# A change to a kernel

A Trainium2 kernel in raw Bass. Each change is traced through the code before it is run; then its result is given, and at the end why.

## The inputs

From the reference program:

~~~python
D_MODEL = 1024
BATCH = 1
SEQ = 512
DEPTH = 1
CTX_LEN = 256
GRID_W = 64
D_MIX = D_MODEL
D_ATTN = D_MIX // 2
D_CONV = D_MIX - D_ATTN
HEAD_DIM = 64
N_Q_HEADS = D_ATTN // HEAD_DIM
N_KV_HEADS = 2
GROUP = N_Q_HEADS // N_KV_HEADS
ROPE_AXIS_DIM = HEAD_DIM // 2
ROPE_THETA = 10000.0
Q_BLOCK = 128
CONV_WIDTH = 31
CONV_PAD = (CONV_WIDTH - 1) // 2
EPS = 1e-6
Q_LO, Q_HI = 0, D_ATTN
K_LO, K_HI = Q_HI, Q_HI + N_KV_HEADS * HEAD_DIM
V_LO, V_HI = K_HI, K_HI + N_KV_HEADS * HEAD_DIM
ZA_LO, ZA_HI = V_HI, V_HI + D_ATTN
GLU_LO, GLU_HI = ZA_HI, ZA_HI + 2 * D_CONV
ZC_LO, ZC_HI = GLU_HI, GLU_HI + D_CONV
D_IN = ZC_HI
DEPTH_2 = 2
BLOCK_Q = 128
LN_EPS = 1e-5
N_SB_HEADS = D_MODEL // (2 * HEAD_DIM)
N_DSA_HEADS = D_MODEL // (2 * HEAD_DIM)
N_IDX_HEADS = 4
IDX_DIM = 64
DSA_TOPK_MAX = 256
N_DIFF_HEADS = D_MODEL // (2 * HEAD_DIM)
DIFF_DIM = HEAD_DIM
D_FF = ((-(-8 * D_MODEL // 3)) + 255) // 256 * 256
SB_W = N_SB_HEADS * HEAD_DIM
DSA_W = N_DSA_HEADS * HEAD_DIM
def setup_inputs(seed=0):
    out = dict(first_inputs(seed))
    for name, value in second_inputs(seed + 1).items():
        if name != "x":
            out[name + "_2"] = value
    return out
def setup_inputs(seed=0):
    import zlib
    import numpy as np
    out = dict(_drawn_inputs(seed))
    spreads = {}
    factors = {'ctx': 3.462,
     'b_mod': 3.222,
     'norm_w': 3.027,
     'q_norm_w': 8.0,
     'k_norm_w': 8.0,
     'conv_b': 7.337,
     'conv_ln_w': 4.039,
     'conv_ln_b': 8.0,
     'b_pw': 6.151,
     'b_mod_2': 3.605,
     'lam_q1_2': 5.914,
     'lam_k1_2': 4.616,
     'lam_q2_2': 4.326,
     'lam_k2_2': 8.0,
     'subln_g_2': 23.225}
    for name, (base, spread) in spreads.items():
        noise = np.random.default_rng([zlib.crc32(name.encode()), seed]).standard_normal(out[name].shape)
        drawn = base * np.exp(spread * noise) if base else spread * noise
        out[name] = jnp.asarray(drawn.astype(out[name].dtype))
    for name, factor in factors.items():
        out[name] = (out[name] * factor).astype(out[name].dtype)
    return out
~~~

## The kernel

This version passes the check below. Parts that the changes do not touch are left out, as marked.

~~~python
from contextlib import ExitStack
import numpy as np
import concourse.bass as bass
from concourse import mybir
ALU = mybir.AluOpType
ACT = mybir.ActivationFunctionType
AX = mybir.AxisListType
F32 = mybir.dt.float32
F32R = mybir.dt.float32r
BF16 = mybir.dt.bfloat16
I32 = mybir.dt.int32
P = 128
SEQ, CTX, D = 512, 256, 1024
TT, CT, KT = SEQ // P, CTX // P, D // P
# ... lines 15 to 45 left out
EVEN_COLS = ((2048, 452), (1536, 512), (0, 512), (512, 512), (1024, 512))
# ... lines 47 to 59 left out
U_LN = (36, 44, 52)
# ... lines 61 to 106 left out
def program(nc, t, out):
    ctx = ExitStack()
    with ctx:
# ... lines 110 to 113 left out
        xT = sb("xT", [P, KT, SEQ])
        with ExitStack() as o:
            sqd, spd = [o.enter_context(nc.sbuf_tensor(n, [P, KT, SEQ], F32)) for n in ("sqd", "spd")]
        uH = sb("uH", [P, KT, SEQ], F32R)
        uL = sb("uL", [P, KT, SEQ], F32R)
        wraw = sb("wraw", [P, 2, KT * WCOL])
        whi = sb("whi", [P, 2, KT * WCOL], F32R)
        wlo = sb("wlo", [P, 2, KT * WCOL], F32R)
        mraw = sb("mraw", [P, 2, 2, GW])
        cols = sb("cols", [P, NCOL])
        cpad = sb("cpad", [P, KT, 32])
# ... lines 125 to 133 left out
        onesD = sb("onesD", [P, P])
# ... lines 135 to 142 left out
        ps = ctx.enter_context(nc.psum_tensor("ps", [P, 8, 512], F32))
        acc, X, modp = ps[:, 0:4, :], ps[:, 4:7, :], ps[:, 7, :]
        wT = [[w[:, s, :].rearrange("p (k n) -> p k n", k=KT) for s in range(2)] for w in (wraw, whi, wlo)]
        wT4 = [[w[:, s, 0:4 * WCOL].rearrange("p (k n) -> p k n", k=4) for s in range(2)] for w in (wraw, whi, wlo)]
        wide = [[w[:, s, :].rearrange("p (k n) -> p k n", k=4) for s in range(2)] for w in (wraw, whi, wlo)]
        pair = [acc[:, 2 * p:2 * p + 2, :].rearrange("p a n -> p (a n)") for p in range(2)]
# ... lines 149 to 165 left out
        hi_done, lo_done, chunk_done = sem("hi_done"), sem("lo_done"), sem("chunk_done")
# ... lines 167 to 171 left out
        u_tmp, u_hi, u_lo = sem("u_tmp"), sem("u_hi"), sem("u_lo")
# ... lines 173 to 190 left out
        ln_pre, ln_m4, ln_sh, ln_pair, ln_six, ln_row, ln_v, ln_far, half_done = [sem(n) for n in (
            "ln_pre", "ln_m4", "ln_sh", "ln_pair", "ln_six", "ln_row", "ln_v", "ln_far", "half_done")]
# ... lines 193 to 195 left out
        odd_tile, odd_vrp, ob_rd, osq_rd, osum_rd, fac_rd, fo_last, even_tile, ixq_rd = [sem(n) for n in (
            "odd_tile", "odd_vrp", "ob_rd", "osq_rd", "osum_rd", "fac_rd", "fo_last", "even_tile", "ixq_rd")]
# ... lines 198 to 221 left out
        ucH = s1("ucH", [P, KT, CTX], F32R)
        ucL = s1("ucL", [P, KT, CTX], F32R)
# ... lines 224 to 257 left out
        sqs, = overlay([("sqs", [P, KT + 4, SEQ], F32)])
# ... lines 259 to 349 left out
        def square(L, x):
            return sqd[:, x] if L % 2 else sqs[:, x]
        def spare(L, i):
            return spd[:, (4, 7, 5, 6)[i]] if L % 2 else sqs[:, KT + i]
# ... lines 354 to 356 left out
        def msum_after(k):
            g, kp = divmod(k, 4)
# ... lines 359 to 363 left out
        def sums_bank(g):
            return acc[:, g, :] if g < 4 else (X[:, 2, :] if g == 8 else modp)
        block = ctx.enter_context(nc.Block())
        @block.sync
        def _(sp):
            def load_chunk(n):
# ... lines 370 to 377 left out
                dst = wT4[0] if n in N_POINT else (wide[0] if N_PW <= n < NC1 else wT[0])
# ... lines 379 to 425 left out
            def up_loads(l):
# ... lines 427 to 430 left out
                with sp.Fori(0, 10) as i:
                    for e, w in ((0, "w_gate_2"), (1, "w_up_2")):
                        p = (N_UP[l] + e) % 2
                        sp.wait_ge(lo_done, 2 * i + (N_UP[l] + e + 1))
                        sp.dma_start(wT[0][p], t[w][l][:, bass.ds(i * WCOL + WCOL, WCOL)]
# ... lines 436 to 445 left out
            for n in range(N_DN[0], N_UP[1]):
                load_chunk(n + 2)
                if n == N_ODD:
                    sp.wait_ge(chunk_done, N_ODD)
# ... lines 450 to 465 left out
        def _(pool):
# ... lines 467 to 475 left out
            g.memset(onesD[:], 1.0 / D)
# ... lines 477 to 487 left out
            def sum_tick(kp, slot, before, i=None):
# ... lines 489 to 496 left out
                else:
                    for kk in range(2):
                        g.tensor_tensor(msum[:], msum[:], w[:, kk], ALU.add).then_inc(msum_rd, 1)
                        pool.wait_ge(msum_rd, at(v + 2 + kk))
# ... lines 501 to 503 left out
            for i in range(4):
                half, e = (slice(HD, P), 0) if i % 2 == 0 else (slice(0, HD), 1)
# ... lines 506 to 514 left out
            for i in range(8):
                w, sl, e = (uH, uL)[i // 2 % 2], i // 4, i % 2
                half = slice(HD, P) if e == 0 else slice(0, HD)
                pool.wait_ge(chunk_done, NC1 + 9 + sl)
                g.memset(w[half, 4 * sl + 1 + e].bitcast(F32), 0.0).then_inc(zero_rd, 1)
            def far_half(L, a):
                q, d = [square(L, x) for x in range(7)], spare(L, 0)
# ... lines 522 to 534 left out
                g.tensor_tensor(q[0], q[0], q[6], ALU.add).then_inc(ln_six, 1)
# ... lines 536 to 584 left out
        def _(pe):
# ... lines 586 to 596 left out
            def tick(g, kp):
# ... lines 598 to 606 left out
                for kk in range(2):
                    for j in range(4):
                        last = mm(sums_bank(g)[32 * j:32 * j + 32, 0:P], cpad[:, 2 * kp + kk, :],
                                  tick_slot(k)[:, kk, j * P:j * P + P],
                                  start=(kp == 0 and kk == 0), stop=(kp == 3 and kk == 1))
# ... lines 612 to 653 left out
            def product(n, a, nk, u0, xh, xl, w_hi, w_lo, turn=None, k0=0, first=True, done=True, ready=u_lo, near=None, ends=None, mid=None):
# ... lines 655 to 662 left out
                for i, (m, k) in enumerate(steps):
                    o = acc[:, 2 * (a % 2) + m, :]
# ... lines 665 to 678 left out
                last.then_inc(chunk_done, 1)
            def by_token(o, n, nt, xh, xl, ncol=WCOL, turn=None, u0=None):
                steps = [(tt, k) for tt in range(nt) for k in range(KT)]
                if u0 is not None:
                    steps = [(tt, k) for k in range(KT) for tt in range(nt)]
                for i, (tt, k) in enumerate(steps):
                    if i == KT and turn is not None:
                        turn_group(turn)
                    if u0 is not None and tt == 0:
                        pe.wait_ge(u_lo, u0 + k + 1)
                    h, l = whi_v[n % 2][:, k, 0:ncol], wlo_v[n % 2][:, k, 0:ncol]
                    oo = o[:, tt * WCOL:tt * WCOL + ncol]
                    xs = slice(tt * P, tt * P + P)
                    mm(oo, xh[:, k, xs], h, start=(k == 0 and (u0 is None or tt % 2 == 0)), stop=False,
                       skip_group_check=u0 is not None)
                    mm(oo, xh[:, k, xs], l, start=False, stop=False, skip_group_check=u0 is not None)
                    last = mm(oo, xl[:, k, xs], h, start=False, stop=(k == KT - 1), skip_group_check=u0 is not None)
                return last
            whi_v, wlo_v = wT[1], wT[2]
# ... lines 698 to 724 left out
            for n in range(N_PW):
                turn = TURN_AT.get(n)
                if N_Q <= n <= N_KV:
                    pe.wait_ge(lo_done, n + 1)
                    acc_gone(pe, n - 2)
                    if n == N_KV:
                        pe.wait_ge(u_lo, U_UC + 8)
                        pe.wait_ge(u_tmp, 16)
                        by_token(X[:, 0, :], n, CT, ucH, ucL)
                    by_token(pair[n % 2], n, TT, uH, uL, turn=turn).then_inc(chunk_done, 1)
                else:
                    product(n, n, KT, U_U if n == 0 else None, uH, uL, wT[1], wT[2], turn, mid=middle(n))
# ... lines 737 to 743 left out
            def scores(p):
# ... lines 745 to 749 left out
                ql, half = slice(qt * P, qt * P + P), [slice(0, HD), slice(HD, P)]
# ... lines 751 to 792 left out
            for j in range(4):
                last = mm(acc[:, 0, :], onesD[:], cy[:, j], start=(j == 0), stop=(j == 3))
# ... lines 795 to 800 left out
            for j in range(4):
                pe.wait_ge(csq_rd, j + 1)
                last = mm(acc[:, 3, :], onesD[:], sgt[:, j % 2], start=(j == 0), stop=(j == 3))
                last.then_inc(cvar, 1)
            def out_half(n):
                b, half = N_HALF[n]
                pe.wait_ge(lo_done, n + 1)
                h_, l_ = wide[1][n % 2], wide[2][n % 2]
                steps = [(m, k) for k in range(4) for m in range(4)] if n < NC1 - 1 else [(m, k) for m in range(4) for k in range(4)]
                for i, (m, k) in enumerate(steps):
                    if half == 0 and m == 0:
                        pe.wait_ge(u_lo, (U_AT, U_CV)[b] + k + 1)
                    if n == N_PW and i == 3:
                        pe.wait_ge(crs, 1)
                    o, ms, x = ps[:, 4 * half + m, :], slice(m * P, m * P + P), 4 * b + k
                    mm(o, h_[:, k, ms], uH[:, x], start=(b == 0 and k == 0), stop=False)
                    mm(o, h_[:, k, ms], uL[:, x], start=False, stop=False)
                    last = mm(o, l_[:, k, ms], uH[:, x], start=False, stop=(b == 1 and k == 3))
                    if n == NC1 - 1 and k == 3 and m < 3:
                        last.then_inc(out_tile, 1)
                last.then_inc(chunk_done, 1)
            def pointwise(n):
# ... lines 823 to 825 left out
                h_, l_ = wT4[1][n % 2], wT4[2][n % 2]
                for m, k in [(m, k) for k in range(4) for m in range(2)] if c == 0 else [(m, k) for m in range(2) for k in range(4)]:
                    if c == 0 and m == 0:
                        pe.wait_ge(u_lo, U_Y + k + 1)
                    o, ms = ps[:, 4 + 2 * c + m, :], slice(m * P, m * P + P)
                    mm(o, h_[:, k, ms], yH[:, k], start=(k == 0), stop=False)
                    mm(o, h_[:, k, ms], yL[:, k], start=False, stop=False)
                    last = mm(o, l_[:, k, ms], yH[:, k], start=False, stop=(k == 3))
                    if c == 1 and m == 0 and k == 3:
                        last.then_inc(out_tile, 1)
                last.then_inc(chunk_done, 1)
# ... lines 837 to 842 left out
            def even_half(n):
                p, b = divmod(n - NC1, 2)
                w_ = EVEN_COLS[p][1]
                pe.wait_ge(lo_done, n + 1)
                h_, l_ = wide[1][n % 2], wide[2][n % 2]
# ... lines 848 to 850 left out
                for s_ in range(16):
                    tt, k = (s_ % 4, s_ // 4) if p == 0 else (s_ // 4, s_ % 4)
                    if p == 0 and tt == 0:
                        pe.wait_ge(u_lo, U_B2 + 4 * b + k + 1)
                    if p and b == 0 and k == 0:
                        even_out(pe, p - 1, (tt,))
                    o, xs, kk = acc[:, tt, 0:w_], slice(tt * P, tt * P + P), 4 * b + k
                    mm(o, uH[:, kk, xs], h_[:, k, 0:w_], start=(kk == 0), stop=False)
                    mm(o, uH[:, kk, xs], l_[:, k, 0:w_], start=False, stop=False)
                    last = mm(o, uL[:, kk, xs], h_[:, k, 0:w_], start=False, stop=(kk == KT - 1))
                    if kk == KT - 1 and tt < 3:
                        last.then_inc(even_tile, 1)
                    if s_ == 15:
                        last.then_inc(chunk_done, 1)
                    yield
            def even_stream():
                for n in range(NC1, NC1 + 10):
                    yield from even_half(n)
# ... lines 869 to 877 left out
            def index_scores(i):
# ... lines 879 to 881 left out
                o, w = X[:, i % 3, 0:(q + 1) * P], slice(0, (q + 1) * P)
# ... lines 883 to 915 left out
            def sb_scores(h):
# ... lines 917 to 921 left out
                for kt in range(4):
                    w = SEQ - kt * P
                    o = z[:, ZOFF[kt]:ZOFF[kt] + w]
                    ks, qs = slice(kt * P, kt * P + P), slice(kt * P, SEQ)
                    mm(o, uH[:, sl + 1 + e, ks], uH[:, sl, qs], start=(kt != 3), stop=False, skip_group_check=True)
                    mm(o, uH[:, sl + 1 + e, ks], uL[:, sl, qs], start=False, stop=False, skip_group_check=True)
                    mm(o, uL[:, sl + 1 + e, ks], uH[:, sl, qs], start=False, stop=False, skip_group_check=True)
                    last = mm(o[:, 0:P], identB[:], smask[:], start=False, stop=True, skip_group_check=True)
                last.then_inc(z_rd, 1)
            def sb_suffix(h):
                z, s_ = region(h), spt[:, h % 2]
                pe.wait_ge(sp_rd, h + 1)
                for kt in range(4):
                    for k2 in range(kt, 4):
                        w = SEQ - k2 * P
                        o0 = ZOFF[kt] + (k2 - kt) * P
                        last = mm(z[:, o0:o0 + w], negtri[:] if k2 == kt else negone[:], s_[:, ZOFF[k2]:ZOFF[k2] + w],
# ... lines 939 to 976 left out
                sb_suffix(h)
                if h in (1, 3):
                    sb_job(h + 3)
                if h == 5:
                    dsa_job(8)
                if h >= 1:
                    sb_values(h - 1)
                if h + 2 < NH:
                    sb_scores(h + 2)
                if h in SB_TURN:
                    pe.wait_ge(job_lo, h + 4)
                    turn_group(SB_TURN[h])
                if h in (1, 3):
                    sb_job(h + 4)
                if h == 5:
                    dsa_job(9)
            def dsa_scores(i):
                h, q = i // 4, i % 4
                w = (q + 1) * P
                if i % 8 == 0:
                    pe.wait_ge(job_lo, 8 + 2 + h // 2)
                if i >= 3:
                    pe.wait_ge(dp_rd, i - 2)
                o, sl = ps[:, 4 + i % 3, 0:w], 4 * ((h // 2) % 2)
                q_h, q_l = uH[:, sl, q * P:q * P + P], uL[:, sl, q * P:q * P + P]
                k_h, k_l = uH[:, 1 + h % 2, 0:w], uL[:, 1 + h % 2, 0:w]
                mm(o, q_h, k_h, start=True, stop=False)
                mm(o, q_h, k_l, start=False, stop=False)
                mm(o, q_l, k_h, start=False, stop=False)
                mm(o, identB[:], cmask[:] if q == 0 else Mk[:, q - 1, 0:w], start=False, stop=True).then_inc(ds_rd, 1)
            def dsa_turn(i):
                q = i % 4
                pe.wait_ge(dp_rd, i + 1)
                if i >= 2:
                    pe.wait_ge(dpt_rd[i % 2], i // 2)
                for c in range(q + 1):
                    last = tr(ps[:, i % 2, c * P:c * P + P], ptd[:, i % 2, c * P:c * P + P], ident[:])
                last.then_inc(dt_rd, 1)
            def dsa_values(i):
                h, q = i // 4, i % 4
                pe.wait_ge(dpt_rd[i % 2], i // 2 + 1)
                if q == 0 and h >= 2:
                    pe.wait_ge(do_rd, h - 1)
                for c in range(q + 1):
                    last = mm(ps[:, 2 + 5 * (h % 2), q * HD:q * HD + HD], ptdT[:, i % 2, c * P:c * P + P],
                              T0[:, c, DSV:DSV + HD], start=(c == 0), stop=(c == q))
                last.then_inc(dpv_rd, 1)
            pe.wait_ge(wgt_rd, NH - 1)
            dsa_scores(0)
            pe.wait_ge(msk_rd, 3)
            dsa_scores(1)
            sb_values(NH - 1)
            pe.wait_ge(so_rd, NH)
            for i in range(NS):
                dsa_turn(i)
                if i in DSA_JOB:
                    dsa_job(9 + DSA_JOB[i])
                if i + 2 < NS:
                    dsa_scores(i + 2)
                if i >= 1:
                    dsa_values(i - 1)
                if i in DSA_TURN:
                    pe.wait_ge(job_lo, 10 + sum(at < i for at in DSA_JOB))
                    turn_group(DSA_TURN[i])
            dsa_values(NS - 1)
            def mixer_out(l, src):
                for k in range(KT):
                    if k >= 3:
                        pe.wait_ge(ao_lo, 8 * l + k - 2)
                    if l and k < KT - 1:
                        pe.wait_ge(fo_rd, k + 1)
                    elif l:
                        pe.wait_ge(fo_last, 1)
                    for tt in range(TT):
                        last = tr(X[:, k % 3, tt * P:tt * P + P], src[:, tt, k * P:k * P + P], ident[:])
                    last.then_inc(aoT, 1)
            def near_mean(L):
                pe.wait_ge(ln_pre, L + 1)
                mm(X[:, 0, :], onesD[:], spare(L, 3), start=True, stop=True).then_inc(ln_m4, 1)
            def moments(L, a):
# ... lines 1057 to 1066 stand in the diff
                for j in range(4):
                    n = n0 + j
                    turn = OUT_TURN.get(j) if l == 0 else None
                    product(n, use_of(n), KT, 8 * l if not j else None, uH, uL, wT[1], wT[2], turn, ready=ao_lo,
                            near=L if j == 2 else None, ends=L if j == 3 else None)
                moments(L, use_of(n0 + 3))
            pe.wait_ge(do_rd, NH)
            mixer_out(0, T0)
            out_product(0, 0, NC1 + 10)
            def feed_forward(l):
                n0, a0 = N_UP[l], use_of(N_UP[l])
                with pe.Fori(0, 11) as i:
                    for e in range(2):
                        p = (n0 + e) % 2
# ... lines 1081 to 1099 stand in the diff
                for j in range(4):
                    a = A_DN[l] + j
                    for c in range(3):
                        n = N_DN[l] + 3 * j + c
                        if j == 0:
                            pe.wait_ge(h_lo, 11 * l + min(11, 4 * c + 4) + 1)
                        product(n, a, min(8, 22 - 8 * c), None, hH, hL, wT[1], wT[2], None, 8 * c, c == 0, c == 2,
                                near=2 * l + 1 if j == 2 and c == 0 else None,
                                ends=2 * l + 1 if j == 3 and c == 2 else None)
                moments(2 * l + 1, A_DN[l] + 3)
            feed_forward(0)
            def odd_half(n):
                p, b = divmod(n - N_ODD, 2)
                pe.wait_ge(lo_done, n + 1)
                h_, l_ = wide[1][n % 2], wide[2][n % 2]
# ... lines 1115 to 1125 stand in the diff
                    mm(o, uH[:, kk, xs], l_[:, k], start=False, stop=False)
                    last = mm(o, uL[:, kk, xs], h_[:, k], start=False, stop=(kk == KT - 1))
                    if kk == KT - 1 and tt < 3:
                        last.then_inc(odd_tile, 1)
                    if s_ == 15:
                        last.then_inc(chunk_done, 1)
                    yield
            def diff_job(h, e, bank):
                r = h // 2
                if bank == 3:
                    odd_out(pe, 5, (3,))
                    pe.wait_ge(job_lo, 13 + 2 * h + e)
                pe.wait_ge(odd_rp, sum(TT - len(TURN_DVE[i]) for i in range(r + 1)))
                pe.wait_ge(odd_vrp, sum(len(TURN_DVE[i]) for i in range(r + 1)))
                c0 = D + 512 * (r % 2) + 256 * e + P * (h % 2)
                for tt in range(TT):
                    last = tr(ps[:, bank, tt * P:tt * P + P], T1[:, tt, c0:c0 + P], ident[:])
                last.then_inc(jobT, 1)
            def diff_scores(i):
                h, q = i // 4, ROWS[i % 4]
                w = (q + 1) * P
                if i % 4 == 0:
                    pe.wait_ge(job_lo, 13 + 2 * h + 2)
                if i > TAIL:
                    pe.wait_ge(fp_rd, i - 1)
                elif i >= 1:
                    pe.wait_ge(fp_rd, i)
                if i == TAIL:
                    odd_out(pe, 5, range(2))
                qs = slice(q * P, q * P + P)
                half = [slice(0, HD), slice(HD, P)]
                o = [ps[:, s_bank(i) + c, 0:w] for c in range(2)]
                for c in range(2):
                    mm(o[c], qkH[half[c], h % 2, 0, qs], qkH[half[c], h % 2, 1, 0:w], start=True, stop=False)
                for c in range(2):
                    mm(o[c], qkH[half[c], h % 2, 0, qs], qkL[half[c], h % 2, 1, 0:w], start=False, stop=False)
                for c in range(2):
                    mm(o[c], qkL[half[c], h % 2, 0, qs], qkH[half[c], h % 2, 1, 0:w], start=False, stop=False)
                for c in range(2):
                    last = mm(o[c][:, q * P:w], identB[:], cmask[:], start=False, stop=True)
                last.then_inc(fs_rd, 1)
            def diff_turn(i):
                pe.wait_ge(fa_rd, i + 1)
                if i >= 1 and i - 1 in JOB_SLOT and p_bank(i) == j_bank(i - 1):
                    h, e = JOB_SLOT[i - 1]
                    pe.wait_ge(job_lo, 13 + 2 * h + e + 1)
                if i == TAIL:
                    odd_out(pe, 5, (2,))
                for c in range(ROWS[i % 4] + 1):
                    last = tr(ps[:, p_bank(i), c * P:c * P + P], pdf[:, i % 2, 0, c * P:c * P + P], ident[:])
                last.then_inc(ft_rd, 1)
            def diff_values(i):
                h, q = i // 4, ROWS[i % 4]
                pe.wait_ge(fpt_rd[i % 2], i // 2 + 1)
                if i in (0, 16):
                    odd_out(pe, 1 if i == 0 else 5, range(4))
                if i % 4 == 0 and h >= 1:
                    pe.wait_ge(ob_rd, h)
                for c in range(q + 1):
                    last = mm(ps[:, 7, q * P:q * P + P], pdT[:, i % 2, c * P:c * P + P],
                              T1[:, c, 2 * D + h * P:2 * D + h * P + P], start=(c == 0), stop=(c == q))
                last.then_inc(fpv_rd, 1)
            def odd_stream():
                for n in range(N_ODD, N_ODD + 12):
                    yield from odd_half(n)
            halves = odd_stream()
            def more(count):
                for _ in range(count):
                    next(halves)
            more(BEFORE - 11)
            pe.wait_ge(mod_rd, 30)
            diff_job(0, 0, 6)
            diff_job(0, 1, 7)
            more(6)
            diff_scores(0)
            more(5)
            diff_turn(0)
            for i in range(NS):
                for j in ahead(i):
                    if j < NS:
# ... lines 1206 to 1222 left out
            for k in range(KT):
# ... lines 1224 to 1229 left out
        def _(act):
# ... lines 1231 to 1243 left out
            def split_high(n):
                slot_full(act, n)
                if n >= 2:
                    act.wait_ge(chunk_done, n - 1)
# ... lines 1248 to 1255 left out
            def high(i, dst):
                act.wait_ge(u_tmp, i + 1)
                A(dst, tmp[:, i % 2, 0:dst.shape[-1]], ACT.Copy).then_inc(u_hi, 1)
# ... lines 1259 to 1286 left out
            for n in range(N_PW):
# ... lines 1288 to 1292 left out
                act.wait_ge(chunk_done, n + 1)
                if n in N_GLU:
                    if n == N_GLU[1]:
                        acc_gone(act, N_GLU[0] + 1)
                    A(sgt[:], acc[:, 2 * (n % 2):2 * (n % 2) + 2, :], ACT.Sigmoid).then_inc(acc_read[n % 2], 2)
# ... lines 1298 to 1313 left out
                elif n >= N_ZA:
                    m = 2 * (n - N_ZA)
                    A(sz[:, m:m + 2, :], acc[:, 2 * (n % 2):2 * (n % 2) + 2, :], ACT.Silu)\
# ... lines 1317 to 1355 left out
            A(utp[:, 0, 0:SEQ], acc[:, 3, :], ACT.Ln, scale=2.0, bias=eps1).then_inc(crs, 1)
# ... lines 1357 to 1360 left out
            for j in range(4):
                i = U_Y + j
                act.wait_ge(ct_rd, j + 1)
                act.wait_ge(u_lo, i - 1)
# ... lines 1365 to 1370 left out
            for n in range(N_PW, NC1):
                act.wait_ge(chunk_done, n + 1)
# ... lines 1373 to 1387 left out
            def even_tile_out(p, tt):
                if tt < 3:
                    act.wait_ge(even_tile, 3 * p + tt + 1)
                else:
                    act.wait_ge(chunk_done, NC1 + 2 * p + 2)
                c0, w = EVEN_COLS[p]
                A(T0[:, tt, c0:c0 + w], acc[:, tt, 0:w], ACT.Copy).then_inc(acc_read[0], 1)
            def even_high(e):
                act.wait_ge(chunk_done, NC1 + e + 1)
# ... lines 1397 to 1424 left out
            act.wait_ge(chunk_done, NC1 + 9)
# ... lines 1426 to 1434 left out
            def sb_high(j):
                p = j // 2
                if j in (0, 2):
                    act.wait_ge(chunk_done, NC1 + 9 + p)
# ... lines 1439 to 1502 left out
            def mixer_high(l, ks=range(KT)):
# ... lines 1504 to 1506 left out
            def squares(L, a, xs):
                for x in xs:
# ... lines 1509 to 1512 left out
                    A(square(L, x), xT[:, x], ACT.Square).then_inc(ln_sq, 1)
# ... lines 1514 to 1519 left out
            def out_steps(L, n0):
                for j in range(4):
# ... lines 1522 to 1526 left out
                    act.wait_ge(chunk_done, n0 + j + 1)
# ... lines 1528 to 1530 left out
            def norm(L, n):
# ... lines 1532 to 1536 left out
                if L < 3:
                    for x in range(8):
                        i = U_LN[L] + x
                        act.wait_ge(u_tmp, i + 1)
                        A(uH[:, x], tmp[:, i % 2], ACT.Identity, bias=fcol[:, L, 1, x:x + 1]).then_inc(u_hi, 1)
                        if x == 2:
                            act.wait_ge(chunk_done, n - 1)
# ... lines 1544 to 1552 left out
            def feed_forward(l):
                n0, a0 = N_UP[l], use_of(N_UP[l])
                with act.Fori(0, 11) as i:
                    act.wait_ge(chunk_done, 2 * i + (n0 + 1))
                    act.wait_ge(h_lo, i + (11 * l + 1))
                    A(tmp[:, :, :], acc[:, 2 * (a0 % 2):2 * (a0 % 2) + 2, :], ACT.Silu).then_inc(acc_read[a0 % 2], 2)
# ... lines 1559 to 1561 left out
                    act.wait_ge(chunk_done, 2 * i + (n0 + 2))
# ... lines 1563 to 1568 left out
                for n in range(N_DN[l], N_DN[l] + 12):
# ... lines 1570 to 1575 left out
                    act.wait_ge(chunk_done, n + 1)
# ... lines 1577 to 1584 left out
            def odd_tile_out(p, tt):
                if tt < 3:
                    act.wait_ge(odd_tile, 3 * p + tt + 1)
                else:
                    act.wait_ge(chunk_done, N_ODD + 2 * p + 2)
# ... lines 1590 to 1596 left out
                A(T1[:, tt, c0:c0 + 512], acc[:, tt, :], ACT.Copy).then_inc(acc_read[0], 1)
            def odd_high(e):
                act.wait_ge(chunk_done, N_ODD + e + 1)
# ... lines 1600 to 1684 left out
        def _(dve):
# ... lines 1686 to 1705 left out
            def low(i, dst, hi):
                dve.wait_ge(u_hi, i + 1)
                V.tensor_tensor(dst, tmp[:, i % 2, 0:dst.shape[-1]], hi.bitcast(F32), ALU.subtract).then_inc(u_lo, 1)
# ... lines 1709 to 1725 left out
            def modulate(i):
                f, c, w = i + 8, i // 8, SEQ if i < 8 else CTX
                dve.wait_ge(xjob, f + 1)
                if i >= 2:
                    dve.wait_ge(u_lo, i - 1)
                V.tensor_scalar(tmp[:, i % 2, 0:w], X[:, f % 3, 0:w], (scS, scC)[c][:, i % 8:i % 8 + 1],
                                mod1[:, i % 8, c:c + 1], ALU.mult, ALU.add).then_inc(u_tmp, 1)
            for i in range(8):
                modulate(i)
                if i >= 1:
                    low(i - 1, uL[:, i - 1], uH[:, i - 1])
            low(7, uL[:, 7], uH[:, 7])
# ... lines 1738 to 1748 left out
            def turn_query(tt):
                v = qtok[:, tt].rearrange("p (h d) -> p h d", d=HD)
                dve.wait_ge(u_lo, U_UC + 8)
# ... lines 1752 to 1791 left out
            for n in range(N_PW):
# ... lines 1793 to 1801 left out
                if n - 1 in N_GLU:
                    j = N_GLU.index(n - 1)
                    dve.wait_ge(chunk_done, n + 1)
                    acc_gone(dve, n - 1)
                    V.tensor_tensor(utp[:, 2 * j:2 * j + 2, PAD:PAD + SEQ], acc[:, 2 * (n % 2):2 * (n % 2) + 2, :],
                                    sgt[:], ALU.mult).then_inc(acc_read[n % 2], 2)
                elif N_Q <= n < N_KV:
                    c0 = WCOL * (n - N_Q)
                    dve.wait_ge(chunk_done, n + 1)
                    V.tensor_copy(qtok[:, 2:4, c0:c0 + WCOL], pair[n % 2][:, 512:1024].rearrange("p (t n) -> p t n", t=2))\
                        .then_inc(acc_read[n % 2], 1)
                elif n == N_KV:
                    dve.wait_ge(chunk_done, n + 1)
# ... lines 1815 to 1829 left out
                if n == N_KV:
                    dve.wait_ge(qrs_rd, 1)
                    dve.wait_ge(u_lo, U_UC + 8)
# ... lines 1833 to 1880 left out
            for j in range(4):
                V.scalar_tensor_tensor(cy[:, j], acc[:, 0, :], -2.0, cy[:, j], ALU.mult, ALU.add).then_inc(cd_rd, 1)
            def attended(j):
                dve.wait_ge(oT, j + 1)
                dve.wait_ge(u_lo, U_AT + j - 1)
                V.tensor_tensor(tmp[:, j % 2], oTp[j], sz[:, j], ALU.mult).then_inc(u_tmp, 1)
            def centred(j):
                V.tensor_tensor(cy[:, j], cy[:, j], utp[:, 0, 0:SEQ], ALU.mult).then_inc(ct_rd, 1)
            attended(0)
            attended(1)
            for j in range(2):
                low(U_AT + j, uL[:, j], uH[:, j])
                attended(j + 2)
            dve.wait_ge(crs, 2)
            centred(0)
            low(U_AT + 2, uL[:, 2], uH[:, 2])
            centred(1)
            low(U_AT + 3, uL[:, 3], uH[:, 3])
            centred(2)
            centred(3)
            for j in range(4):
                low(U_Y + j, yL[:, j], yH[:, j])
            def rope_angles():
# ... lines 1904 to 1906 left out
                ang, kk, red = [tmp[:, 0, i * P:i * P + P] for i in range(3)]
# ... lines 1908 to 1910 left out
                for i, (turn, shift) in enumerate(((0.25, float(np.pi / 2)), (0.0, 0.0))):
                    link(V.tensor_scalar(kk, ang, float(1 / (2 * np.pi)), turn, ALU.mult, ALU.add))
                    link(V.tensor_scalar(kk, kk, ROUND, None, ALU.add))
                    link(V.tensor_scalar(kk, kk, -ROUND, None, ALU.add))
                    link(V.scalar_tensor_tensor(red, kk, -PI2[0], ang, ALU.mult, ALU.add))
                    link(V.scalar_tensor_tensor(red, kk, -PI2[1], red, ALU.mult, ALU.add))
                    link(V.scalar_tensor_tensor(red, kk, -PI2[2], red, ALU.mult, ALU.add))
# ... lines 1918 to 1933 left out
            def sum_group(g_):
                for kt in range(KT):
# ... lines 1936 to 1938 left out
            def convolved(j):
                dve.wait_ge(u_lo, U_CV + j - 1)
# ... lines 1941 to 1946 left out
            def scaled(i, x, sc, sh):
                dve.wait_ge(u_lo, i - 1)
# ... lines 1949 to 1951 left out
            def turned_low(x):
                low(U_B2 + x, uL[:, x], uH[:, x])
            dve.wait_ge(chunk_done, N_PW + 1)
            split_low(N_PW + 2)
            dve.wait_ge(chunk_done, N_PW + 2)
# ... lines 1957 to 1959 left out
            low(U_CV, uL[:, 4], uH[:, 4])
            dve.wait_ge(out_tile, 1)
            convolved(2)
            low(U_CV + 1, uL[:, 5], uH[:, 5])
            dve.wait_ge(chunk_done, N_PW + 3)
            convolved(3)
            low(U_CV + 2, uL[:, 6], uH[:, 6])
            low(U_CV + 3, uL[:, 7], uH[:, 7])
# ... lines 1968 to 1971 left out
            dve.wait_ge(chunk_done, N_PW + 4)
# ... lines 1973 to 1977 left out
            dve.wait_ge(chunk_done, N_PW + 5)
# ... lines 1979 to 1990 left out
            dve.wait_ge(chunk_done, NC1)
# ... lines 1992 to 2018 left out
            def even_tile_out(p, tt):
                if tt < 3:
                    dve.wait_ge(even_tile, 3 * p + tt + 1)
                else:
                    dve.wait_ge(chunk_done, NC1 + 2 * p + 2)
                c0, w = EVEN_COLS[p]
                V.tensor_copy(T0[:, tt, c0:c0 + w], acc[:, tt, 0:w]).then_inc(acc_read[1], 1)
# ... lines 2026 to 2092 left out
            for p in range(4):
# ... lines 2094 to 2124 left out
                if p == 0:
                    for kt in range(4, KT):
# ... lines 2127 to 2136 left out
                if p == 2:
                    turn_rest()
                    for kt in range(4, KT):
# ... lines 2140 to 2145 left out
            def job_low(j, sl, bank, keys):
                dve.wait_ge(job_hi, j + 1)
                if keys:
                    V.tensor_tensor(uL[0:HD, sl + 1], ps[0:HD, bank, :], uH[0:HD, sl + 1].bitcast(F32), ALU.subtract)
                    V.tensor_tensor(uL[HD:P, sl + 2], ps[HD:P, bank, :], uH[HD:P, sl + 2].bitcast(F32),
                                    ALU.subtract).then_inc(job_lo, 1)
                else:
                    V.scalar_tensor_tensor(uL[:, sl], ps[:, bank, :], 0.125, uH[:, sl].bitcast(F32),
# ... lines 2154 to 2237 left out
            sum_step(17, 7)
            dsa_out(NH - 1)
            def mixer_low(l, ks=range(KT)):
                for k in ks:
                    dve.wait_ge(ao_hi, 8 * l + k + 1)
                    V.tensor_tensor(uL[:, k], X[:, k % 3, :], uH[:, k].bitcast(F32), ALU.subtract).then_inc(ao_lo, 1)
            def fold(L):
                l = L // 2
                gain = cols[:, (VLMG, VLFG)[L % 2] + 8 * l:(VLMG, VLFG)[L % 2] + 8 * l + 8]
                bias = cols[:, (VLMB, VLFB)[L % 2] + 8 * l:(VLMB, VLFB)[L % 2] + 8 * l + 8]
                f = [fcol[:, L, i] for i in range(4)]
                if L < 3:
                    sc_, sh = (mod(l, 4), mod(l, 3)) if L % 2 == 0 else (mod(1, 1), mod(1, 0))
                    link(V.scalar_tensor_tensor(f[0], sc_, 1.0, gain, ALU.add, ALU.mult))
                    link(V.scalar_tensor_tensor(f[1], sc_, 1.0, bias, ALU.add, ALU.mult))
                    link(V.tensor_tensor(f[1], f[1], sh, ALU.add))
                a = ALPHA if L < 3 else 1.0
                link(V.tensor_scalar(f[2], gain, a, None, ALU.mult))
                link(V.tensor_scalar(f[3], bias, a, None, ALU.mult))
            def add_out(L, n, j, a):
                if j < 3:
                    dve.wait_ge(chunk_done, n + 1)
                else:
                    dve.wait_ge(half_done, L + 1)
                for m in range(2):
                    x = 2 * j + m
                    if x == 7:
                        dve.wait_ge(chunk_done, n + 1)
                    V.scalar_tensor_tensor(xT[:, x], acc[:, 2 * (a % 2) + m, :], g1p[:, L, x:x + 1], xT[:, x],
                                           ALU.mult, ALU.add).then_inc(acc_read[a % 2], 1)
            def near_sum(L, a):
                acc_gone(dve, a - 2)
                acc_gone(dve, a - 3)
                V.tensor_tensor(spare(L, 3), xT[:, 0], xT[:, 1], ALU.add)
                link(V.tensor_tensor(spare(L, 2), xT[:, 2], xT[:, 3], ALU.add))
                V.tensor_tensor(spare(L, 3), spare(L, 3), spare(L, 2), ALU.add).then_inc(ln_pre, 1)
            def shift(L):
                dve.wait_ge(ln_m4, L + 1)
                for x in (4, 5, 0, 1, 2, 3, 6, 7):
                    last = V.scalar_tensor_tensor(xT[:, x], X[:, 0, :], -2.0, xT[:, x], ALU.mult, ALU.add)
                    if x < 4:
                        last.then_inc(ln_d, 1)
                last.then_inc(ln_sh, 1)
                dve.wait_ge(ln_sh, L + 1)
            def out_steps(L, l, n0):
                dve.wait_ge(ax_rd, 8 * (L + 1))
                link(V.tensor_scalar(g1p[:, L], mod(l, 2), 1.0, None, ALU.add))
                for j in range(4):
                    n = n0 + j
                    if j == 2:
                        shift(L)
                    if j == 3:
                        dve.wait_ge(mod_rd, 16 if L == 0 else 30)
                        fold(L)
                    add_out(L, n, j, use_of(n))
                    if j == 1:
                        near_sum(L, use_of(n0 + 3))
                    if j < 3:
                        split_low(n + 2)
                    if l == 0 and j in OUT_TURN:
                        group_columns(OUT_TURN[j])
                        sum_group(18)
            def norm(L, n):
                sq, var, R = spare(L, 3), spare(L, 2), X[:, 2, :]
                def centred(x):
                    V.tensor_tensor(xT[:, x], xT[:, x], X[:, 0, :], ALU.subtract).then_inc(ln_t, 1)
                def low_part(x):
                    i = U_LN[L] + x
                    dve.wait_ge(u_hi, i + 1)
                    V.scalar_tensor_tensor(uL[:, x], tmp[:, i % 2], fcol[:, L, 1, x:x + 1], uH[:, x].bitcast(F32),
                                           ALU.add, ALU.subtract).then_inc(u_lo, 1)
                dve.wait_ge(ln_row, L + 1)
                dve.wait_ge(ln_var, L + 1)
                V.tensor_tensor(var, X[:, 1, :], sq, ALU.subtract).then_inc(ln_v, 1)
                for x in range(3):
                    centred(x)
                dve.wait_ge(ln_rs, 2 * L + 2)
                for x in range(8):
                    i = U_LN[L] + x
                    dve.wait_ge(u_lo, i - 1)
# ... lines 2318 to 2327 stand in the diff
                for x in range(8):
                    V.tensor_tensor(xT[:, x], xT[:, x], R, ALU.mult).then_inc(ln_t, 1)
            def last_norm(L):
                row, sq, var = spare(L, 1), spare(L, 3), spare(L, 2)
                dve.wait_ge(ln_row, L + 1)
                link(V.tensor_tensor(sq, row, row, ALU.mult))
                for x in range(4):
                    if x == 1:
                        dve.wait_ge(ln_var, L + 1)
                        V.tensor_tensor(var, X[:, 1, :], sq, ALU.subtract).then_inc(ln_v, 1)
                    V.tensor_tensor(xT[:, x], xT[:, x], row, ALU.subtract).then_inc(ln_t, 1)
                dve.wait_ge(ln_rs, 2 * L + 2)
                for x in range(8):
                    if x < 4:
                        dve.wait_ge(ln_t, 16 * L + 4)
                    else:
                        dve.wait_ge(ln_far, x - 3)
                    V.tensor_tensor(xT[:, x], xT[:, x], tmp[:, 0], ALU.mult).then_inc(ln_t, 1)
            mixer_low(0)
            out_steps(0, 0, NC1 + 10)
            norm(0, N_UP[0] + 1)
            def feed_forward(l):
                n0, a0 = N_UP[l], use_of(N_UP[l])
                L = 2 * l + 1
                if l == 0:
                    dve.wait_ge(mod_rd, 18)
                    V.tensor_scalar(g1p[:, 1], mod(0, 5), 1.0, None, ALU.add).then_inc(h_lo, 1)
                with dve.Fori(0, 11) as i:
                    if l == 0:
                        dve.wait_ge(modT, i + 19)
                        V.tensor_tensor(mod2[:, bass.ds(4 * i + 48, 4)], modp[:, 0:4],
                                        cols[:, bass.ds(4 * i + (VBM2 + 48), 4)], ALU.add).then_inc(mod_rd, 1)
                    p = n0 % 2
                    dve.wait_ge(hi_done, 2 * i + (n0 + 3))
                    V.tensor_tensor(wlo[:, p, :], wraw[:, p, :], whi[:, p, :].bitcast(F32), ALU.subtract).then_inc(lo_done, 1)
                    p = 1 - p
                    dve.wait_ge(chunk_done, 2 * i + (n0 + 2))
                    dve.wait_ge(acc_read[a0 % 2], 2 * i + acc_count(a0))
                    V.tensor_tensor(tmp[:, :, :], tmp[:, :, :], acc[:, 2 * ((a0 + 1) % 2):2 * ((a0 + 1) % 2) + 2, :],
                                    ALU.mult).then_inc(acc_read[(a0 + 1) % 2], 2)
                    dve.wait_ge(hi_done, 2 * i + (n0 + 4))
                    V.tensor_tensor(wlo[:, p, :], wraw[:, p, :], whi[:, p, :].bitcast(F32), ALU.subtract).then_inc(lo_done, 1)
                    dve.wait_ge(h_hi, i + (11 * l + 1))
                    fl = [w[:, :, :].rearrange("p k n -> p (k n)")[:, bass.ds(i * 1024, 1024)] for w in (hL, hH)]
                    V.tensor_tensor(fl[0], tmp[:, :, :].rearrange("p k n -> p (k n)"), fl[1].bitcast(F32),
                                    ALU.subtract).then_inc(h_lo, 1)
                if l == 0:
                    group_columns(29)
                if l == 0:
                    dve.wait_ge(h_lo, 1)
                else:
                    link(V.tensor_scalar(g1p[:, L], mod(l, 5), 1.0, None, ALU.add))
                dve.wait_ge(ax_rd, 8 * (L + 1))
                for j in range(4):
                    for c in range(3):
                        n = N_DN[l] + 3 * j + c
                        if j == 2 and c == 1:
                            shift(L)
                        if j == 3 and c == 1:
                            dve.wait_ge(mod_rd, 30)
                            fold(L)
                        if c == 2:
                            add_out(L, n, j, A_DN[l] + j)
                        if j == 1 and c == 2:
                            near_sum(L, A_DN[l] + 3)
                        if n + 2 < NCH and (j < 3 or c < 2):
                            split_low(n + 2)
                if l == 0:
                    norm(L, N_ODD + 1)
                else:
                    last_norm(L)
            feed_forward(0)
            def odd_tile_out(p, tt):
                if tt < 3:
                    dve.wait_ge(odd_tile, 3 * p + tt + 1)
                else:
                    dve.wait_ge(chunk_done, N_ODD + 2 * p + 2)
                if p in PAIR_PIECE:
                    r = PAIR_PIECE.index(p)
                    if r >= 2:
# ... lines 2408 to 2411 left out
                V.tensor_copy(T1[:, tt, c0:c0 + 512], acc[:, tt, :]).then_inc(acc_read[1], 1)
            def odd_low(e, half):
                n = N_ODD + e + 2
                c = slice(1024 * half, 1024 * half + 1024)
# ... lines 2416 to 2568 left out
~~~

## The check

Each version is built for the chip and then run in the instruction-level simulator with its race detector on. The run must end, and the outputs must be finite and agree with the reference within bounds. A version can fail by a data race, a semaphore race, a deadlock, NaN or inf, wrong values, a read of memory that it has not written, or a refusal by the build. The simulator fills memory that was never written with NaN and refuses most reads of bytes that still belong to an earlier tile.

## Change 1, to the kernel above

~~~diff
--- before.py
+++ after.py
@@ -1057,10 +1057,10 @@
                 pe.wait_ge(ln_pair, L + 1)
                 pe.wait_ge(ln_sh, L + 1)
                 mm(X[:, 0, :], onesD[:], spare(L, 0), start=True, stop=False)
+                pe.wait_ge(ln_six, L + 1)
+                mm(X[:, 1, :], onesD[:], square(L, 0), start=True, stop=False)
                 acc_tile(pe, a, 1)
                 mm(X[:, 0, :], onesD[:], xT[:, 7], start=False, stop=True).then_inc(ln_mean, 1)
-                pe.wait_ge(ln_six, L + 1)
-                mm(X[:, 1, :], onesD[:], square(L, 0), start=True, stop=False)
                 pe.wait_ge(ln_sq, 8 * L + 8)
                 mm(X[:, 1, :], onesD[:], square(L, 7), start=False, stop=True).then_inc(ln_var, 1)
             def out_product(L, l, n0):
@@ -1081,19 +1081,25 @@
                         pa = (a0 + e) % 2
                         pe.wait_ge(lo_done, 2 * i + (n0 + e + 1))
                         pe.wait_ge(acc_read[pa], 2 * i + acc_count(a0 + e - 2))
-                        for s_ in range(2 * KT):
-                            if s_ == KT and e == 0 and l == 0:
+                        w_ = [[wT[j][p][:, :, m * P:m * P + P] for m in range(2)] for j in (1, 2)]
+                        o = [acc[:, 2 * pa + m, :] for m in range(2)]
+                        for k in range(KT if e == 0 else 0):
+                            if k == KT // 2 and l == 0:
                                 pe.wait_ge(msum_rd, 11 * i + msum_at(19))
                                 pe.wait_ge(mod_rd, i + 18)
                                 add_partitions(modp)
-                            k, m = (s_ // 2, s_ % 2) if e == 0 else (s_ % KT, s_ // KT)
-                            if e == 0 and m == 0:
-                                pe.wait_ge(u_lo, U_LN[2 * l] + k + 1)
-                            o = acc[:, 2 * pa + m, :]
-                            h_, l_ = wT[1][p][:, k, m * P:m * P + P], wT[2][p][:, k, m * P:m * P + P]
-                            mm(o, h_, uH[:, k], start=(k == 0), stop=False)
-                            mm(o, h_, uL[:, k], start=False, stop=False)
-                            last = mm(o, l_, uH[:, k], start=False, stop=(k == KT - 1))
+                            pe.wait_ge(u_hi, U_LN[2 * l] + k + 1)
+                            for m in range(2):
+                                mm(o[m], w_[0][m][:, k], uH[:, k], start=(k == 0), stop=False)
+                                mm(o[m], w_[1][m][:, k], uH[:, k], start=False, stop=False)
+                            pe.wait_ge(u_lo, U_LN[2 * l] + k + 1)
+                            for m in range(2):
+                                last = mm(o[m], w_[0][m][:, k], uL[:, k], start=False, stop=(k == KT - 1))
+                        for s_ in range(2 * KT if e else 0):
+                            m, k = divmod(s_, KT)
+                            mm(o[m], w_[0][m][:, k], uH[:, k], start=(k == 0), stop=False)
+                            mm(o[m], w_[0][m][:, k], uL[:, k], start=False, stop=False)
+                            last = mm(o[m], w_[1][m][:, k], uH[:, k], start=False, stop=(k == KT - 1))
                         last.then_inc(chunk_done, 1)
                 if l == 0:
                     turn_group(29)
@@ -1115,11 +1121,25 @@
                 if n == N_ODD:
                     acc_gone(pe, use_of(N_ODD) - 1)
                     acc_gone(pe, use_of(N_ODD) - 2)
-                for s_ in range(16):
-                    tt, k = (s_ % 4, s_ // 4) if p == 0 else (s_ // 4, s_ % 4)
-                    if p == 0 and tt == 0:
-                        pe.wait_ge(u_lo, U_LN[1] + 4 * b + k + 1)
-                    if p and b == 0 and k == 0:
+                for k in range(4 if p == 0 else 0):
+                    kk = 4 * b + k
+                    pe.wait_ge(u_hi, U_LN[1] + kk + 1)
+                    for tt in range(TT):
+                        xs = slice(tt * P, tt * P + P)
+                        mm(acc[:, tt, :], uH[:, kk, xs], h_[:, k], start=(kk == 0), stop=False)
+                        mm(acc[:, tt, :], uH[:, kk, xs], l_[:, k], start=False, stop=False)
+                    pe.wait_ge(u_lo, U_LN[1] + kk + 1)
+                    for tt in range(TT):
+                        xs = slice(tt * P, tt * P + P)
+                        last = mm(acc[:, tt, :], uL[:, kk, xs], h_[:, k], start=False, stop=(kk == KT - 1))
+                        if kk == KT - 1 and tt < 3:
+                            last.then_inc(odd_tile, 1)
+                        if k == 3 and tt == 3:
+                            last.then_inc(chunk_done, 1)
+                        yield
+                for s_ in range(16 if p else 0):
+                    tt, k = divmod(s_, 4)
+                    if b == 0 and k == 0:
                         odd_out(pe, p - 1, (tt,))
                     o, xs, kk = acc[:, tt, :], slice(tt * P, tt * P + P), 4 * b + k
                     mm(o, uH[:, kk, xs], h_[:, k], start=(kk == 0), stop=False)
@@ -2318,10 +2338,10 @@
                     dve.wait_ge(ln_t, 16 * L + x + 1)
                     V.scalar_tensor_tensor(tmp[:, i % 2], xT[:, x], fcol[:, L, 0, x:x + 1], R,
                                            ALU.mult, ALU.mult).then_inc(u_tmp, 1)
-                    if x + 3 < 8:
-                        centred(x + 3)
                     if x:
                         low_part(x - 1)
+                        if x + 2 < 8:
+                            centred(x + 2)
                     if x == 4:
                         split_low(n)
                 low_part(7)
~~~

### Trace

1. The diff, in its order.
   - `moments`: the `ln_six` wait and the starting matmul into `X[:, 1, :]` (bank 5) move ahead of `acc_tile(pe, a, 1)` and the closing matmul into `X[:, 0, :]` (bank 4).
   - `feed_forward` on the tensor queue: for e=0, uH products wait on `u_hi`, and uL products on `u_lo`. For e=1 the loop is rewritten. It touches acc banks 2*pa+m, `whi`, `wlo`, `uH`, `uL`, `msum_rd`, `mod_rd` and `chunk_done`.
   - `odd_half`: p=0 gets the same split over four banks, with its own `odd_tile`, `chunk_done` and `yield`. p>0 keeps the old loop.
   - `norm` on the vector queue: `centred` moves after `low_part` and its index becomes x+2.

2. Hunk 1, bank 5. Could the early `start=True` destroy something still being read?
   - For even L, the last users of bank 5 are the mixer transposes at k=1, 4 and 7, read by `mixer_low`, which then increments `ao_lo`. `out_product` passes `ready=ao_lo` for its first product, which consumes all eight planes before `moments`.
   - For odd L, the last reader is `V.tensor_tensor(var, X[:, 1, :], sq, ALU.subtract)` in the preceding norm. The vector queue reaches `shift(L)` only later, and `pe.wait_ge(ln_sh, L + 1)` stands before the new matmul.
   - The operand `square(L, 0)` is still behind `ln_six`. The bank is safe without the `acc_tile` wait.

3. Hunk 1, two open groups. Bank 4 is opened by `near_mean` or by the printed `start=True`, and bank 5 is now opened before bank 4 closes. The Trainium skill's PSUM page states that `first_mm` clears written-bits only in the bank it writes, so bank 4's partial sum survives.

4. Hunk 1, cycle. Can `ln_six` depend on `ln_mean`, which is now issued after it?
   - `ln_six` is raised by `g.tensor_tensor(q[0], q[0], q[6], ...)`, so it needs squares 0 to 6.
   - Square 6 needs `xT[:, 6]`. `add_out` writes that after `half_done`, before its x=7 wait on `chunk_done`; the last product precedes `moments` on the tensor queue.
   - The printed data path never uses the mean. Whether the scalar queue places a mean-dependent instruction before square 6 is in left-out lines. No printed line shows such an order, and the separate `half_done` feeds plane 6 ahead of plane 7.

5. Hunk 2, first trip, l=0, i=0, e=0.
   - k=0 waits `u_hi` ≥ 37. The scalar engine writes `A(uH[:, x], ...).then_inc(u_hi, 1)` at i=36+x, and `low_part(x)` waits for the same value i+1, so the count means that plane.
   - Both weight halves are behind `lo_done` ≥ n0+1, and low weights exist only after high ones.
   - uL is read only after `u_lo` ≥ 37. At k=7 the numbers are 44 and 44. For l=1 the base is `U_LN[2]`=52, giving 53 to 60.
   - On middle trip i=5 all of these are already met.

6. Hunk 2, accumulators. Did the dropped early `u_lo` wait also guard acc?
   - `acc_read[pa]` ≥ 2*i + `acc_count(a0 + e - 2)` still stands before the loop and covers the former occupant of the same two banks.
   - For m=0 and m=1 the first write has start=(k==0), into separate banks. The other products do not start, and the last uL product has stop at k=7.
   - `w_[0]` is whi and `w_[1]` is wlo, so the three terms are hi·hi, lo·hi and hi·lo, each once per k and m. `last` is m=1, k=7, the final matmul; in-order matmul completion makes one `chunk_done` sufficient.

7. Hunk 2, the modulation work and e=1. Formerly `add_partitions(modp)` ran at s_=8, which is k=4, m=0, before its wait. It now runs at k==KT//2=4, before its wait, with the same `msum_rd` and `mod_rd` values. For e=1, `divmod(s_, 8)` gives m=0 with k=0..7, then m=1; the old indices were the same. `range(0)` skips each unused loop, and `last` is bound on both branches.

8. Hunk 3, p=0.
   - N_ODD: b=0, kk=0..3, `u_hi` 45..48. Next half: b=1, kk=4..7, `u_hi` 49..52, and `u_lo` alike.
   - Each half yields 4×4=16 times, as before, so `more(count)` stays aligned over the twelve halves.
   - `odd_tile` rises three times at kk=7, tt=0..2, each after that bank's final product. `chunk_done` rises once per half at k=3, tt=3.
   - The two `acc_gone` waits remain before the first start in each of banks 0 to 3.
   - For p>0, `divmod(s_, 4)` gives the old tt and k, and `odd_out` remains at b=0, k=0.

9. Hunk 4, coverage and hazards.
   - Before the loop, `centred` 0, 1, 2 run. Trip x=0 adds none; x=1 adds 3; x=2 adds 4; x=3 adds 5; x=4 adds 6; x=5 adds 7; x=6 and 7 add none. Every plane is centred once, in order, so `ln_t` counts keep their meaning.
   - Trip x=3 waits `ln_t` ≥ 16L+4, raised in trip 1. Trip 7 waits for 16L+8, raised in trip 5. No wait precedes its own producer.
   - At trip x, `u_lo` ≥ i-1 protects `tmp[:, i % 2]`: `low_part(x-2)` was issued in trip x-1.

10. Hunk 4, cycle and lifetime. `low_part(x-1)` waits for the scalar engine, which needs only `u_tmp` of x-1, already issued. At x=2 the scalar queue waits `chunk_done` ≥ n-1, all earlier chunks, not one fed by this norm. Could bank 4 be overwritten before the later `centred(7)`? The next tensor work on banks 4 to 7 that uses odd results needs p=0 planes complete, hence `u_lo` for plane 7, after trip 5. In feed_forward the next bank-4 writer follows `ln_pre`, later on the vector queue.

11. Weighing. The riskiest new access is the read of `uH[:, k]` before its low part exists; `pe.wait_ge(u_hi, U_LN[...] + k + 1)` closes it. Remaining doubt lies in the unseen scalar order behind `ln_six`. No printed line yields a fault, so the forecast is that the version passes.

Verdict before the run: it passes the check (chance of passing: 88 in 100).

### Result

The version passed the check. It also gave the right result on a Trainium2 chip.

## Why change 1 passed

A near version deadlocked:

~~~text
DeadlockException: Deadlock detected!
simulate(): machine quiescent with 15 timeline(s) still parked — deadlock:
  Core 0: PE waits for DVE, DVE waits for ACT, ACT waits for PE.
  The program has branches, so an instruction said to be still to come may never run.
  Core 0: PE is stuck at I-5706 (EventSemaphore, just before kernel.py:1143): lo_done (Sem114) is 67 and must be >= 68. DVE I-11449 (TensorTensor, kern
~~~

From that version to this one:

~~~diff
--- before.py
+++ after.py
@@ -1135,4 +1135,6 @@
                         if kk == KT - 1 and tt < 3:
                             last.then_inc(odd_tile, 1)
+                        if k == 3 and tt == 3:
+                            last.then_inc(chunk_done, 1)
                         yield
                 for s_ in range(16 if p else 0):
~~~

The easiest place to break is the new p == 0 loop of `odd_half`: it replaces a loop that ended in `if s_ == 15: last.then_inc(chunk_done, 1)`, and now only the p > 0 halves run that line. The lines `if k == 3 and tt == 3: last.then_inc(chunk_done, 1)` restore one increment per half, after that half's last matmul.

The near version lacks exactly these two lines. The first two odd halves then never count. For these halves `odd_high(e)` holds the scalar queue at `act.wait_ge(chunk_done, N_ODD + e + 1)`, so the weights two chunks on, `N_ODD + e + 2`, are not split. Vector waits for scalar, and PE waits at `pe.wait_ge(lo_done, n + 1)`. That is the message's ring, "PE waits for DVE, DVE waits for ACT, ACT waits for PE", with `lo_done` 67 against 68. So n is 67, likely the first p == 1 half (e = 0), whose weight split needs a `chunk_done` of 66.

The new early reads of `uH` are held by `pe.wait_ge(u_hi, ... + k + 1)`, and those of `uL` by the matching `u_lo` wait. The rule, from code and message: each half raises `chunk_done` exactly once.

The trace in hindsight. The forecast was right. Step 8 decided it: it counted `chunk_done` "once per half at k=3, tt=3", the very increment the near version lacks, though it did not follow the ring that its loss would close. One clause of step 3 is wrong: `near_mean` issues its matmul with `start=True, stop=True`, so it leaves no group open, and only the printed `start=True` in `moments` opens bank 4 there; the step's conclusion stands. The recounts hold: `u_hi` 37 to 44, 45 to 52 and 53 to 60, 16 yields per half, and `centred` 3 to 7 in trips 1 to 5. Step 4 left open the scalar order behind `ln_six`, and step 10's account of later bank 4 writers leaned on left-out lines; the run ended without deadlock or race, which settles both for the simulator, and the chip run gave the right result. Step 2's reading of `product` also rests on left-out lines.

To carry over. When a loop is split into branches by a condition, recount each semaphore increment per branch, above all the final one that lets another engine refill the operand slots two chunks later.
